# A change to a kernel

A Trainium2 kernel in Tile for eight cores. Each change is traced through the code before it is run; then its result is given, and at the end why.

## The inputs

From the reference program:

~~~python
D_MODEL = 1024
BATCH = 1
SEQ = 1024
DEPTH = 1
D_HEAD = 64
A_WIDTH = D_MODEL // 4
B_HEADS = (D_MODEL // 2) // D_HEAD
B_WIDTH = B_HEADS * D_HEAD
C_WIDTH = D_MODEL // 4
D_MIX = A_WIDTH + B_WIDTH + C_WIDTH
SPLIT_SIZES = (A_WIDTH, A_WIDTH, A_WIDTH,
               B_WIDTH, B_WIDTH, B_WIDTH,
               C_WIDTH, C_WIDTH)
IN_COLS = sum(SPLIT_SIZES)
DILATED_BRANCHES = ((128, 1), (512, 4), (2048, 16))
BLK = 128
NUM_BUCKETS = 32
MAX_DISTANCE = 2048
SHORT_CONV = 3
CONFORMER_CONV = 31
FFN_CONV = 3
D_FF = ((8 * D_MODEL // 3 + 127) // 128) * 128
EPS = 1e-6
NEG = -1e30
kernel_name = 'hybrid_shortconv_dilatedattn_conformer_trunk'
_drawn_inputs = setup_float32
def setup_float32(seed: int = 0) -> dict:
    key = jax.random.key(0)
    ks = jax.random.split(key, 20)
    f32 = jnp.float32
    def nrm(k, shape, scale):
        return jax.random.normal(k, shape, f32) * scale
    return {
        'x': nrm(ks[0], (BATCH, SEQ, D_MODEL), 1.0),
        'norm_mix_g': 1.0 + nrm(ks[1], (DEPTH, D_MODEL), 0.02),
        'w_in': nrm(ks[2], (DEPTH, D_MODEL, IN_COLS), D_MODEL ** -0.5),
        'conv_a_w': nrm(ks[3], (DEPTH, SHORT_CONV, A_WIDTH), SHORT_CONV ** -0.5),
        'conv_c_w': nrm(ks[4], (DEPTH, CONFORMER_CONV, C_WIDTH), CONFORMER_CONV ** -0.5),
        'conv_c_b': nrm(ks[5], (DEPTH, C_WIDTH), 0.02),
        'ln_c_g': 1.0 + nrm(ks[6], (DEPTH, C_WIDTH), 0.02),
        'ln_c_b': nrm(ks[7], (DEPTH, C_WIDTH), 0.02),
        'out_norm_g': 1.0 + nrm(ks[8], (DEPTH, D_MIX), 0.02),
        'w_out': nrm(ks[9], (DEPTH, D_MIX, D_MODEL), D_MIX ** -0.5),
        'norm_ffn_g': 1.0 + nrm(ks[10], (DEPTH, D_MODEL), 0.02),
        'w_up': nrm(ks[11], (DEPTH, D_MODEL, 2 * D_FF), D_MODEL ** -0.5),
        'conv_f_w': nrm(ks[12], (DEPTH, FFN_CONV, 2 * D_FF), FFN_CONV ** -0.5),
        'w_down': nrm(ks[13], (DEPTH, D_FF, D_MODEL), D_FF ** -0.5),
        'rel_bias': nrm(ks[14], (NUM_BUCKETS, B_HEADS), 0.5),
        'final_g': 1.0 + nrm(ks[15], (D_MODEL,), 0.02),
    }
def setup_float32(seed=0):
    import zlib
    import numpy as np
    out = dict(_drawn_inputs(seed))
    spreads = {}
    factors = {'conv_c_b': 3.675,
     'ln_c_g': 5.919,
     'ln_c_b': 7.292,
     'out_norm_g': 3.947,
     'norm_ffn_g': 5.157,
     'final_g': 2.867}
    for name, (base, spread) in spreads.items():
        noise = np.random.default_rng([zlib.crc32(name.encode()), seed]).standard_normal(out[name].shape)
        drawn = base * np.exp(spread * noise) if base else spread * noise
        out[name] = __import__('jax').numpy.asarray(drawn.astype(out[name].dtype))
    for name, factor in factors.items():
        out[name] = (out[name] * factor).astype(out[name].dtype)
    return out
def setup_inputs():
    return {k: jnp.asarray(v).astype(jnp.bfloat16) for k, v in setup_float32(0).items()}
~~~

## The kernel

This version passes the check below. Parts that the changes do not touch are left out, as marked.

~~~python
import math
import ml_dtypes
import numpy as np
import concourse.bass as bass
import concourse.tile as tile
from concourse import mybir
BF = mybir.dt.bfloat16
F32 = mybir.dt.float32
AF = mybir.ActivationFunctionType
ALU = mybir.AluOpType
AX = mybir.AxisListType
NEG = -1e30
EPS = 1e-6
S = 1024
D = 1024
DFF = 2816
L1, L3 = 383, 255
def input_shard_spec():
    return {}
def _bucket(dist):
    d = np.maximum(dist, 1).astype(np.float32)
    large = 16 + (np.log(d / np.float32(16)) / np.float32(math.log(128.0)) * np.float32(16)).astype(np.int32)
    large = np.minimum(large, 31)
    return np.where(dist < 16, dist, large)
def _onehots():
    cols = []
    for dil in (1, 4):
        m = np.arange(L1)
        for rel in (255 - m, m - 127):
            cols.append((rel, (rel >= 0) & (rel <= 128), dil))
    m = np.arange(L1)
    m3 = np.arange(L3)
    for rel in (127 - m3, m3 - 127):
        cols.append((rel, (rel >= 0) & (rel % 2 == 0), 8))
    out = []
    for rel, ok, dil in cols:
        b = _bucket(np.maximum(rel, 0) * dil)
        a = np.zeros((33, rel.size), np.float32)
# ... lines 39 to 43 left out
        out.append(a)
    return out
def _consts():
    ident = np.eye(128, dtype=np.float32)
    p = np.arange(128)
    A2 = np.zeros((128, 4, 128), np.float32)
    for r in range(4):
        A2[p, r, 4 * (p % 32) + r] = 1
    A3 = np.zeros((128, 8, 128), np.float32)
    for i in range(8):
        A3[p, i, 8 * (p % 16) + i] = 1
    m2 = (p[:, None] // 32 == np.arange(4)[None]).astype(np.float32)
    m3 = (p[:, None] // 16 == np.arange(8)[None]).astype(np.float32)
    return np.concatenate(
        [ident, -ident, ident[::-1], A2.reshape(128, -1), A3.reshape(128, -1), m2, m3], axis=1
    ).astype(ml_dtypes.bfloat16)
def kernel(tc, ins, outs):
    nc = tc.nc
    out = outs[0]
    x = ins["x"][0]
    w_in = ins["w_in"][0].rearrange("(k p) n -> p k n", p=128)
    w_out = ins["w_out"][0]
# ... lines 66 to 71 stand in the diff
    hm = np.ones((8, 128), np.float32)
    hm[0] = 0
    hm_t = nc.inline_tensor(hm, name="c_hm")
    scr = nc.dram_tensor("c_scr", [1, ohw], BF)
    I32 = mybir.dt.int32
    pid = nc.sync.partition_id()
    from contextlib import ExitStack
    with ExitStack() as st:
        pool = st.enter_context(tc.sbuf_pool(name="main", bufs=1))
        psum = st.enter_context(tc.psum_pool(name="ps", bufs=6))
        psacc = st.enter_context(tc.psum_pool(name="psacc", bufs=1))
        early_cm = ExitStack()
        early = early_cm.enter_context(tc.sbuf_pool(name="early", bufs=1))
        def PS(shape, dt=F32, name="ps"):
            return psum.tile(shape, dt, name=name, tag="ps")
        rb = pool.tile([33, 1], BF, name="rb")
        nc.vector.memset(rb[32:33, :], 1.0)
        nc.sync.dma_start(out=rb[0:32, :], in_=ins["rel_bias"][:, bass.ds(pid, 1)])
        xts = []
        xT = early.tile([128, 8, 32 + S], BF, name="xT")
        vec = early.tile([70, 128], BF, name="vec")
        vecb = early.tile([24, 128], BF, name="vecb")
        cfl = pool.tile([44, 3, 128], BF, name="cf")
        gb8 = early.tile([8, 64], BF, name="gb8")
        VO = {}
        rows = [0, 0]
        def vrow(eng, which, nm, src, n):
            t = (vec, vecb)[which]
            r = rows[which]
            eng.dma_start(out=t[r : r + n, :], in_=src)
            VO[nm] = (which, r)
            rows[which] += n
        wqkv = early.tile([128, 8, 192], BF, name="wqkv")
        oht = early.tile([33, ohw], BF, name="oht")
        idn = pool.tile([128, 384], BF, name="idn")
        cst = early.tile([128, 1548], BF, name="cst")
        nc.scalar.dma_start(out=oht[:], in_=oh_t[:, :])
        nc.scalar.dma_start(out=idn[:], in_=cst_t[:, 0:384])
        ident = idn[:, 0:128]
# ... lines 111 to 118 left out
        def load_x(i):
            xt = early.tile([128, D], BF, name="xt", tag="xt", bufs=8)
            nc.sync.dma_start(out=xt[:], in_=x[128 * i : 128 * i + 128, :])
            xts.append(xt)
        for i in range(4):
            load_x(i)
        for j in range(3):
            nc.sync.dma_start(
                out=wqkv[:, :, 64 * j : 64 * j + 64],
                in_=w_in[:, :, bass.ds(pid * 64 + 768 + 512 * j, 64)],
            )
        for i in range(4, 8):
            load_x(i)
# ... lines 132 to 138 stand in the diff
        nc.vector.memset(ones[:, 1, :], 1.0 / 512)
        nc.vector.memset(ones[:, 2, :], 1.0 / 1024)
        one1 = pool.tile([128, 1], F32, name="one1")
        nc.vector.memset(one1[:], 1.0)
        nc.gpsimd.memset(xT[:, :, 0:32], 0.0)
        nc.gpsimd.memset(Rr[:, 0:32], 0.0)
        oT = [psacc.tile([128, 512], F32, name=f"oT{i}") for i in range(2)]
# ... lines 146 to 181 stand in the diff
        for kk in range(2):
            nc.sync.dma_start(out=w_a[:, 4 * kk : 4 * kk + 4, :], in_=w_in[:, 4 * kk : 4 * kk + 4, 0:768])
        vrow(nc.sync, 1, "lg", ins["ln_c_g"][0].rearrange("(h p) -> h p", p=128), 2)
        vrow(nc.sync, 1, "lb", ins["ln_c_b"][0].rearrange("(h p) -> h p", p=128), 2)
        nc.sync.dma_start(out=gb8[:], in_=ins["out_norm_g"][0, 256:768].rearrange("(h p) -> h p", p=64))
        dg = early.tile([128, 62, 128], BF, name="dg")
        P1 = early.tile([128, 8, 256], BF, name="P1")
        P2a = early.tile([128, 4, 256], BF, name="P2a")
        P2b = early.tile([128, 4, 128], BF, name="P2b")
        P3 = early.tile([128, 8, 128], BF, name="P3")
        qa = early.tile([65, S], BF, name="qa")
        ka = early.tile([65, S], BF, name="ka")
        vT = early.tile([64, S], BF, name="vT")
        dr = early.tile([65, 1024], F32, name="dr")
        num = early.tile([64, 1024], BF, name="num")
        woa = early.tile([128, 2, D], BF, name="woa")
        wob = early.tile([64, 8, D], BF, name="wob")
        woc = early.tile([128, 2, D], BF, name="woc")
        nc.sync.dma_start(out=wob[:], in_=w_out[256:768, :].rearrange("(k p) n -> p k n", p=64))
        vrow(nc.sync, 1, "goa", ins["out_norm_g"][0, 0:256].rearrange("(h p) -> h p", p=128), 2)
        vrow(nc.sync, 1, "goc", ins["out_norm_g"][0, 768:1024].rearrange("(h p) -> h p", p=128), 2)
# ... lines 203 to 208 left out
        def load_wup(t, c):
# ... lines 210 to 212 left out
            wup.append(t)
# ... lines 214 to 216 left out
        def vtrans(which):
            n = rows[which]
            vps = PS([128, n], BF, name="vps")
            nc.tensor.transpose(vps[:], (vec, vecb)[which][0:n, :], ident[0:n, 0:n])
            nc.vector.tensor_copy(vecT[which][:, 0:n], vps[:])
# ... lines 222 to 228 stand in the diff
        junk = early.tile([128, D], BF, name="junk")
        nc.gpsimd.memset(ka[64:65, :], 1.0)
        def xtile(i):
            tp = PS([128, 8, 128], BF, name="tp")
            for k in range(8):
# ... lines 234 to 244 stand in the diff
                    nc.tensor.matmul(
                        rp[:, j, :],
                        lhsT=rsb[:, w, 4 * n + j : 4 * n + j + 1].to_broadcast([128, 128]),
                        rhs=ident,
                        start=(w == 0),
# ... lines 250 to 287 stand in the diff
            nc.vector.tensor_tensor(hTo[:], hTo[:], ro[:].unsqueeze(1).to_broadcast([128, 8, 160]), op=ALU.mult)
            nc.vector.tensor_copy(xTo[:], xT[:, :, bass.ds(pdve + 30, 130)])
        Vb = []
        for b in range(3):
            vb = early.tile([128, 8, 128], BF, name=f"V{b}")
            nc.gpsimd.memset(vb[:, :, 64:128], 1.0)
            Vb.append(vb)
        def vtrans3(b):
            vp = PS([128, 8, 64], BF, name="vp")
            for i in range(8):
                if b == 0:
                    src = vT[:, 128 * i : 128 * i + 128]
                elif b == 1:
                    r, n = i // 2, i % 2
                    src = vT[:, 512 * n + r : 512 * n + 512 : 4]
                else:
                    src = vT[:, i : 1024 : 8]
                nc.tensor.transpose(vp[:, i, :], src, ident[0:64, 0:64])
            nc.scalar.copy(Vb[b][:, :, 0:64], vp[:])
        u = pool.tile([128, 2, 160], BF, name="u")
        def cproj(h):
            cp = PS([128, 2, 160], name="cp")
            for j in (1, 0):
                for k in range(8):
                    c = 256 * j + 128 * h
# ... lines 313 to 319 stand in the diff
            for j in range(3):
                c = 256 * j + 128 * h
                for k in range(8):
                    nc.tensor.matmul(ap[:, j, :], lhsT=w_a[:, k, c : c + 128], rhs=hTo[:, k, 28:160], start=(k == 0), stop=(k == 7))
            nc.scalar.copy(asb[:, h, :, :], ap[:])
        q64, k64 = qa[0:64, :], ka[0:64, :]
# ... lines 326 to 332 left out
        def score(dst, q, k, bias):
            nc.tensor.matmul(dst, lhsT=q, rhs=k, start=True, stop=False)
            nc.tensor.matmul(dst, lhsT=flip, rhs=bias, start=False, stop=True)
        def rmax(dst, src):
            nc.vector.tensor_reduce(dst, src, axis=AX.X, op=ALU.max)
        def qb(n):
            return q64[:, 128 * n : 128 * n + 128]
        def g1(n):
            sp = PS([128, 2, 256], name="sp")
            for j in range(2):
                score(sp[:, j, :], qb(n + j), k64[:, 128 * (n + j - 1) : 128 * (n + j + 1)], T1)
            rmax(m1[:, n : n + 2], sp[:])
        def g1e():
            sp = PS([128, 512], name="sp")
            score(sp[:, 0:256], qb(7), k64[:, 768:1024], T1)
            score(sp[:, 256:384], qb(0), k64[:, 0:128], T1[:, 128:256])
            rmax(m1[:, 7:8], sp[:, 0:256])
            rmax(m1[:, 0:1], sp[:, 256:384])
        def g2(rr):
            sp = PS([128, 2, 256], name="sp")
            for j in range(2):
                r = 2 * rr + j
                score(sp[:, j, :], q4[:, r, 128:256], k4[:, r, :], T2)
            rmax(m2[:, 1, 2 * rr : 2 * rr + 2], sp[:])
        def g2e():
            sp = PS([128, 4, 128], name="sp")
            for r in range(4):
                score(sp[:, r, :], q4[:, r, 0:128], k4[:, r, 0:128], T2[:, 128:256])
            rmax(m2[:, 0, :], sp[:])
        def g3(h):
            sp = PS([128, 4, 128], name="sp")
            for j in range(4):
# ... lines 365 to 373 stand in the diff
            X2[:],
            m2[:].rearrange("p n r -> p r n").unsqueeze(3).to_broadcast([128, 4, 2, 4]),
# ... lines 376 to 384 stand in the diff
            m3[:].unsqueeze(2).to_broadcast([128, 8, 8]),
# ... lines 386 to 423 stand in the diff
        nc.vector.tensor_copy(gbT[:], gbps[:])
        for h in range(8):
            nc.vector.tensor_scalar(wob[:, h, :], wob[:, h, :], gbT[:, h : h + 1], None, op0=ALU.mult)
        ya = pool.tile([128, 2, 130], BF, name="ya")
        yaf = pool.tile([128, 2, 130], F32, name="yaf")
        for h in range(2):
            ah = pool.tile([128, 132], F32, name=f"ah{h}")
            nc.gpsimd.tensor_tensor(ah[:], asb[:, h, 2, :], asb[:, h, 0, :], op=ALU.mult)
            ta = pool.tile([128, 130], F32, name=f"ta{h}")
            nc.gpsimd.tensor_scalar(ta[:], ah[:, 0:130], V("ca", h), None, op0=ALU.mult)
            for j in (1, 2):
                tb = pool.tile([128, 130], F32, name="tb", tag="tb", bufs=2)
                nc.gpsimd.tensor_scalar(tb[:], ah[:, j : j + 130], V("ca", 2 * j + h), None, op0=ALU.mult)
                nc.gpsimd.tensor_tensor(ta[:], ta[:], tb[:], op=ALU.add)
            nc.gpsimd.tensor_tensor(yaf[:, h, :], asb[:, h, 1, 2:132], ta[:], op=ALU.mult)
        qf4 = qa[:].rearrange("p (s r) -> p r s", r=4)
# ... lines 440 to 523 stand in the diff
                n = 4 * bk + j
                nc.tensor.matmul(rps[:, j, :], lhsT=rdb[:, n : n + 1].to_broadcast([128, 64]), rhs=ident, start=True, stop=True)
            nc.vector.tensor_tensor(
                ysend[:, 4 * bk : 4 * bk + 4, 2:130],
                rps[:],
                num[:, 512 * bk : 512 * bk + 512].rearrange("p (s t) -> p s t", s=4),
# ... lines 530 to 537 stand in the diff
            inc = cc.remote_dma_broadcast_einops(yrecv[:], ysend[:], remote_sem=recv, rearrange="R p S f -> S p R f")
            cc.wait_inc(recv, inc, acquire=[yrecv[:]])
        ones256, ones512, ones1024 = ones[:, 0, :], ones[:, 1, :], ones[:, 2, :]
# ... lines 541 to 587 stand in the diff
            t = late.tile([128, 2, D], BF, name=f"wdn{c}")
            nc.sync.dma_start(out=t[:], in_=w_down[:, 2 * c : 2 * c + 2, :])
# ... lines 590 to 595 stand in the diff
            op = PS([128, nm, 130], name="op")
            for j in range(nm):
                ms = slice(128 * (m0 + j), 128 * (m0 + j) + 128)
                for h in range(2):
                    nc.tensor.matmul(op[:, j, :], lhsT=woa[:, h, ms], rhs=ya[:, h, :], start=(h == 0), stop=False)
                for h in range(2):
                    nc.tensor.matmul(op[:, j, :], lhsT=woc[:, h, ms], rhs=yc[:, h, :], start=False, stop=(h == 1))
            nc.vector.tensor_tensor(x2p[:, m0 : m0 + nm, :], op[:], xTo[:, m0 : m0 + nm, :], op=ALU.add)
        cfps = PS([128, 3, 64], BF, name="cfps")
        for j in range(3):
# ... lines 606 to 618 stand in the diff
            for j in range(nm):
                ms = slice(128 * (m0 + j), 128 * (m0 + j) + 128)
                for h in range(8):
                    nc.tensor.matmul(op[:, j, :], lhsT=wob[:, h, ms], rhs=yrecv[:, h, :], start=(h == 0), stop=(h == 7))
            ob3 = pool.tile([128, nm, 130], F32, name="ob3", tag="ob3", bufs=2)
            nc.vector.tensor_tensor(ob3[:], op[:], rbn[:].unsqueeze(1).to_broadcast([128, nm, 130]), op=ALU.mult)
            ms = slice(m0, m0 + nm)
            nc.vector.tensor_tensor(x2T[:, ms, :], ob3[:], x2p[:, ms, :], op=ALU.add)
# ... lines 627 to 639 stand in the diff
        for h in range(2):
            for k in range(4):
                nc.tensor.matmul(
                    dn[h][:, 128 * k : 128 * k + 128],
                    lhsT=x2T[:, 4 * h + k, 2:130],
                    rhs=ident,
                    start=(k == 0),
                    stop=False,
                    skip_group_check=True,
                )
        def down(m):
            for h in range(2):
                nc.tensor.matmul(
# ... lines 653 to 657 left out
                    skip_group_check=True,
                )
        for m in range(22):
            up = PS([128, 2, 130], name="up")
            cv = []
            for j in range(2):
                for k in range(8):
                    nc.tensor.matmul(up[:, j, :], lhsT=wup[m // 2][:, k, j, 128 * (m % 2) : 128 * (m % 2) + 128], rhs=h2T[:, k, :], start=(k == 0), stop=(k == 7))
                ci = 22 * j + m
                t = wk.tile([128, 128], F32, name=f"t{j}", tag=f"t{j}")
                nc.scalar.activation(t[:], up[:, j, 2:130], AF.Copy, scale=cfT[:, 2, ci : ci + 1])
                for q in (1, 0):
                    nc.vector.scalar_tensor_tensor(
                        t[:], up[:, j, q : q + 128], cfT[:, q, ci : ci + 1], t[:], op0=ALU.mult, op1=ALU.add
                    )
                cv.append(t)
            sg = wk.tile([128, 128], F32, name="sg", tag="sg")
            nc.scalar.activation(sg[:], cv[0][:], AF.Silu)
            nc.gpsimd.tensor_tensor(gT[:, m, :], sg[:], cv[1][:], op=ALU.mult)
            if m >= 6:
                down(m - 6)
        for m in range(16, 22):
            down(m)
        fs = pool.tile([128, 4], F32, name="fs")
        jk = late.tile([128, 512], BF, name="jk")
# ... lines 683 to 689 stand in the diff
                ob[:, 512 * h : 512 * h + 512], dn[h][:], fs[:, 3:4], gfin[:, 512 * h : 512 * h + 512], op0=ALU.mult, op1=ALU.mult
            )
        oall = pool.tile([128, 8, D], BF, name="oall", tag="gather")
        with tc.collective(replica_groups=groups, shared_outs=[oall[:]], sems=1) as cc:
# ... lines 694 to 697 left out
~~~

## The check

Each version is built for the chip and then run in the instruction-level simulator with its race detector on. The run must end, and the outputs must be finite and agree with the reference within bounds. A version can fail by a data race, a semaphore race, a deadlock, NaN or inf, wrong values, a read of memory that it has not written, or a refusal by the build. The simulator fills memory that was never written with NaN and refuses most reads of bytes that still belong to an earlier tile. Tile gives a tile its slot at its first write; tiles of one tag take their slots in the order in which the code first writes them, while other ready work may be reordered; a deadlock over slots is found when the kernel is built. The race detector takes semaphore waits and drains, with what follows from them, as order. Queue order serves between TensorE's matmuls and transposes, except in the row-tile case below; on another engine it does not order a compute instruction's write after an earlier compute instruction's read, whatever the distance. It also counts as data races, when nothing orders them, two engines on one PSUM bank and 32-partition quadrant, reads included; two matmuls from different row tiles of one tiling mode into one bank and quadrant; and two Pool instructions in which different Q7 cores both read or both write the same 16 partitions, the cores being counted from each operand's start partition. A wait on an engine's compute instruction covers its earlier compute instructions. Most reads of SBUF or PSUM bytes last written under another tensor's name are refused, padding included.

## Change 1, to the kernel above

~~~diff
--- before.py
+++ after.py
@@ -66,6 +66,7 @@
     w_up = ins["w_up"][0].rearrange("(k p) n -> p k n", p=128)
     w_down = ins["w_down"][0].rearrange("(k p) n -> p k n", p=128)
     oh = _onehots()
+    oh.append(np.zeros((33, -sum(a.shape[1] for a in oh) % 128), np.float32))
     ohw = sum(a.shape[1] for a in oh)
     oh_t = nc.inline_tensor(np.concatenate(oh, axis=1).astype(ml_dtypes.bfloat16), name="c_oh")
     cst_t = nc.inline_tensor(_consts(), name="c_cst")
@@ -132,7 +133,6 @@
         hmask = pool.tile([128, 1], F32, name="hmask")
         nc.sync.dma_start(out=hmask[:], in_=hm_t[bass.ds(pid, 1), :].rearrange("a p -> p a"))
         Rr = early.tile([128, 32 + S], F32, name="Rr")
-        bvec = early.tile([1, ohw], BF, name="bvec")
         ones = pool.tile([128, 4, 128], BF, name="ones")
         nc.vector.memset(ones[:, 3, :], 1.0)
         nc.vector.memset(ones[:, 0, :], 1.0 / 256)
@@ -146,36 +146,37 @@
         def warm(n):
             for _ in range(n):
                 nc.tensor.matmul(oT[0][:], lhsT=ones[:, 3, :], rhs=ones[:].rearrange("p a b -> p (a b)"), start=True, stop=True, skip_group_check=True)
-        warm(6)
-        def rsq(eng, dst, src, shape, nm, scale=1.0):
-            a = pool.tile(shape, F32, name=nm + "a", tag="rsqa")
-            t = pool.tile(shape, F32, name=nm + "t", tag="rsqt")
-            y = pool.tile(shape, F32, name=nm + "y", tag="rsqy")
-            eng.tensor_scalar(a[:], src, scale, EPS, op0=ALU.mult, op1=ALU.add)
-            eng.tensor_scalar(t[:].bitcast(I32), a[:].bitcast(I32), 1, None, op0=ALU.logical_shift_right)
-            eng.tensor_scalar(y[:].bitcast(I32), t[:].bitcast(I32), -1, 0x5F3759DF, op0=ALU.mult, op1=ALU.add)
-            for it in range(2):
-                eng.tensor_tensor(t[:], y[:], y[:], op=ALU.mult)
-                eng.scalar_tensor_tensor(t[:], t[:], -0.5, a[:], op0=ALU.mult, op1=ALU.mult)
-                eng.scalar_tensor_tensor(dst if it == 1 else y[:], t[:], 1.5, y[:], op0=ALU.add, op1=ALU.mult)
+        cmat = pool.tile([128, 2, 128], BF, name="cmat")
+        nc.gpsimd.memset(cmat[:, 1, :], -1.0 / 256)
+        mhalf = pool.tile([128, 4], F32, name="mhalf")
+        nc.gpsimd.memset(mhalf[:], -0.5)
+        MS = mybir.EngineType
+        ms1 = ExitStack()
+        ms1.enter_context(tc.manual_schedule(engines={MS.PE, MS.Activation, MS.DVE}))
+        warm(4)
         offs = np.cumsum([0] + [a.shape[1] for a in oh])
-        for o in range(0, ohw, 512):
-            n = min(512, ohw - o)
-            bp = PS([1, n], name="bp")
-            nc.tensor.matmul(bp[:], lhsT=rb[:], rhs=oht[:, o : o + n], start=True, stop=True)
-            nc.vector.tensor_copy(bvec[:, o : o + n], bp[:])
-        nc.gpsimd.dma_start(out=scr[:, :], in_=bvec[:])
+        nb = ohw // 128
+        bp = PS([128, nb], name="bp")
+        for b in range(nb):
+            nc.tensor.matmul(bp[:, b : b + 1], lhsT=oht[:, 128 * b : 128 * b + 128], rhs=rb[:], start=True, stop=True)
+        bvt = early.tile([128, nb], BF, name="bvt")
+        nc.vector.tensor_copy(bvt[:], bp[:])
+        bq = PS([nb, 128], BF, name="bq")
+        nc.tensor.transpose(bq[:], bvt[:], ident)
+        bvec = early.tile([nb, 128], BF, name="bvec")
+        nc.vector.tensor_copy(bvec[:], bq[:])
+        nc.gpsimd.dma_start(out=scr[:, :].rearrange("o (b p) -> (o b) p", p=128), in_=bvec[:])
         T12 = early.tile([128, 4, 256], BF, name="T12")
         T33 = early.tile([128, 2, 128], BF, name="T33")
-        nc.gpsimd.dma_start(out=T12[:], in_=bass.AP(scr, 0, [[1, 128], [L1, 4], [1, 256]]))
-        nc.gpsimd.dma_start(out=T33[:], in_=bass.AP(scr, int(offs[4]), [[1, 128], [L3, 2], [1, 128]]))
         T1, TT1, T2, TT2 = (T12[:, i, :] for i in range(4))
         T3, TT3 = (T33[:, i, :] for i in range(2))
         w_c = early.tile([128, 8, 512], BF, name="w_c")
         w_a = early.tile([128, 8, 768], BF, name="w_a")
-        nc.gpsimd.memset(w_c[0:1, 0, 0:1], 0.0)
         for kk in range(2):
             nc.sync.dma_start(out=w_c[:, 4 * kk : 4 * kk + 4, :], in_=w_in[:, 4 * kk : 4 * kk + 4, 2304:2816])
+            if kk == 0:
+                nc.sync.dma_start(out=T12[:], in_=bass.AP(scr, 0, [[1, 128], [L1, 4], [1, 256]]))
+                nc.sync.dma_start(out=T33[:], in_=bass.AP(scr, int(offs[4]), [[1, 128], [L3, 2], [1, 128]]))
         nc.sync.dma_start(out=cst[:], in_=cst_t[:, 384:1932])
         vrow(nc.sync, 1, "ca", ins["conv_a_w"][0].rearrange("j (h p) -> (j h) p", p=128), 6)
         vrow(nc.sync, 1, "cb", ins["conv_c_b"][0].rearrange("(h p) -> h p", p=128), 2)
@@ -222,7 +223,6 @@
         def V(nm, i=0):
             w, r = VO[nm]
             return vecT[w][:, r + i : r + i + 1]
-        vtrans(0)
         ss = pool.tile([128, 8], F32, name="ss")
         rs = pool.tile([128, 8], F32, name="rs")
         rsb = pool.tile([128, 2, 8], BF, name="rsb")
@@ -234,11 +234,13 @@
                 nc.tensor.transpose(tp[:, k, :], xts[i][:, 128 * k : 128 * k + 128], ident)
             nc.scalar.activation(junk[:], xts[i][:], AF.Square, accum_out=ss[:, i : i + 1])
             nc.vector.tensor_copy(xT[:, :, 32 + 128 * i : 160 + 128 * i], tp[:])
+        def rstd(n):
+            g = slice(4 * n, 4 * n + 4)
+            nc.gpsimd.tensor_scalar(rs[:, g], ss[:, g], 1.0 / D, EPS, op0=ALU.mult, op1=ALU.add)
+            nc.gpsimd.tensor_tensor(rs[:, g], rs[:, g], mhalf[:], op=ALU.pow)
+            nc.gpsimd.tensor_copy(rsb[:, 0, g], rs[:, g])
+            nc.gpsimd.tensor_tensor(rsb[:, 1, g], rs[:, g], rsb[:, 0, g], op=ALU.subtract)
         def rows_of_rstd(n):
-            g = slice(4 * n, 4 * n + 4)
-            rsq(nc.vector, rs[:, g], ss[:, g], [128, 4], f"rx{n}", 1.0 / D)
-            nc.vector.tensor_copy(rsb[:, 0, g], rs[:, g])
-            nc.vector.tensor_tensor(rsb[:, 1, g], rs[:, g], rsb[:, 0, g], op=ALU.subtract)
             rp = PS([128, 4, 128], name="rrp")
             for j in range(4):
                 for w in range(2):
@@ -250,38 +252,60 @@
                         stop=(w == 1),
                     )
             nc.scalar.copy(Rr[:, 32 + 512 * n : 544 + 512 * n], rp[:].rearrange("p j q -> p (j q)"))
-        def qkv(n):
+        zps, zvs = {}, {}
+        def zqk(n):
+            xs = slice(32 + 512 * n, 544 + 512 * n)
+            zps[n] = PS([128, 512], name="zqk")
+            for k in range(8):
+                nc.tensor.matmul(zps[n][:], lhsT=wqkv[:, k, 0:128], rhs=xT[:, k, xs], start=(k == 0), stop=(k == 7))
+        def zv(n):
+            xs = slice(32 + 512 * n, 544 + 512 * n)
+            zvs[n] = PS([64, 512], name="zv")
+            for k in range(8):
+                nc.tensor.matmul(zvs[n][:], lhsT=wqkv[:, k, 128:192], rhs=xT[:, k, xs], start=(k == 0), stop=(k == 7))
+        def evac(n):
             sl = slice(512 * n, 512 * n + 512)
             xs = slice(32 + 512 * n, 544 + 512 * n)
-            zp = PS([128, 512], name="zqk")
-            for k in range(8):
-                nc.tensor.matmul(zp[:], lhsT=wqkv[:, k, 0:128], rhs=xT[:, k, xs], start=(k == 0), stop=(k == 7))
-            zv = PS([64, 512], name="zv")
-            for k in range(8):
-                nc.tensor.matmul(zv[:], lhsT=wqkv[:, k, 128:192], rhs=xT[:, k, xs], start=(k == 0), stop=(k == 7))
-                if k == 3:
-                    rows_of_rstd(n)
-            nc.vector.scalar_tensor_tensor(qa[0:64, sl], zp[0:64, :], 0.125, Rr[0:64, xs], op0=ALU.mult, op1=ALU.mult)
-            nc.vector.tensor_tensor(ka[0:64, sl], zp[64:128, :], Rr[64:128, xs], op=ALU.mult)
-            nc.vector.tensor_tensor(vT[:, sl], zv[:], Rr[0:64, xs], op=ALU.mult)
-        for i in range(4):
-            xtile(i)
+            nc.vector.scalar_tensor_tensor(qa[0:64, sl], zps[n][0:64, :], 0.125, Rr[0:64, xs], op0=ALU.mult, op1=ALU.mult)
+            nc.vector.tensor_tensor(ka[0:64, sl], zps[n][64:128, :], Rr[64:128, xs], op=ALU.mult)
+            nc.vector.tensor_tensor(vT[:, sl], zvs[n][:], Rr[0:64, xs], op=ALU.mult)
+        xtile(0)
+        vtrans(0)
+        nc.vector.tensor_scalar(cmat[:, 0, :], ident, -1.0 / 256, None, op0=ALU.add)
         for k in range(8):
             nc.vector.tensor_scalar(wqkv[:, k, :], wqkv[:, k, :], V("g_mix", k), None, op0=ALU.mult)
-        for h in range(2):
-            for j in range(31):
+        for i in range(1, 4):
+            xtile(i)
+        dga = 0
+        def dgs(n):
+            nonlocal dga
+            for i in range(dga, dga + n):
+                h, j = i // 31, i % 31
                 nc.gpsimd.tensor_scalar(dg[:, 2 * j + h, :], ident, V("cc", 2 * j + h), 0.5, op0=ALU.mult, op1=ALU.mult)
+            dga += n
+        dgs(8)
+        rstd(0)
+        dgs(8)
+        zqk(0)
         xtile(4)
-        qkv(0)
-        for i in range(5, 8):
-            xtile(i)
-        qkv(1)
+        xtile(5)
+        zv(0)
+        rows_of_rstd(0)
+        xtile(6)
+        xtile(7)
+        rstd(1)
+        dgs(46)
+        evac(0)
+        zqk(1)
+        rows_of_rstd(1)
+        zv(1)
         pact = nc.scalar.partition_id() * 128
         pdve = nc.vector.partition_id() * 128
         hTo = early.tile([128, 8, 160], BF, name="hTo")
         xTo = pool.tile([128, 8, 130], BF, name="xTo")
         for k in range(8):
             nc.scalar.activation(hTo[:, k, :], xT[:, k, bass.ds(pact, 160)], AF.Copy, scale=V("g_mix", k))
+        evac(1)
         def own():
             ro = pool.tile([128, 160], BF, name="ro")
             nc.vector.tensor_copy(ro[:], Rr[:, bass.ds(pdve, 160)])
@@ -313,7 +337,7 @@
                     nc.tensor.matmul(cp[:, j, :], lhsT=w_c[:, k, c : c + 128], rhs=hTo[:, k, :], start=(k == 0), stop=(k == 7))
             th = pool.tile([128, 160], F32, name=f"sig{h}")
             nc.scalar.activation(th[:], cp[:, 1, :], AF.Tanh, scale=0.5)
-            nc.vector.scalar_tensor_tensor(u[:, h, :], th[:], 1.0, cp[:, 0, :], op0=ALU.add, op1=ALU.mult)
+            return lambda: nc.vector.scalar_tensor_tensor(u[:, h, :], th[:], 1.0, cp[:, 0, :], op0=ALU.add, op1=ALU.mult)
         asb = pool.tile([128, 2, 3, 132], BF, name="asb")
         def aproj(h):
             ap = PS([128, 3, 132], name="ap")
@@ -365,9 +389,18 @@
                 i = 4 * h + j
                 score(sp[:, j, :], q8[:, i, :], k8[:, i, :], T3)
             rmax(m3[:, 4 * h : 4 * h + 4], sp[:])
+        uc = pool.tile([128, 2, 130], BF, name="uc")
+        cps = []
+        def conv(h, lo, hi):
+            if lo == 0:
+                cps.append(PS([128, 130], name="cvp"))
+            for j in range(lo, hi):
+                nc.tensor.matmul(cps[h][:], lhsT=dg[:, 2 * j + h, :], rhs=u[:, h, j : j + 130], start=(j == 0), stop=(j == 30))
+            if hi == 31:
+                nc.scalar.activation(uc[:, h, :], cps[h][:], AF.Identity, bias=V("cb", h))
         g2(0)
+        g2(1)
         own()
-        g2(1)
         g2e()
         X2 = pool.tile([128, 4, 2, 4], BF, name="X2")
         nc.vector.tensor_tensor(
@@ -376,9 +409,9 @@
             mk2.unsqueeze(1).unsqueeze(1).to_broadcast([128, 4, 2, 4]),
             op=ALU.mult,
         )
-        cproj(0)
         g3(0)
         g3(1)
+        u0 = cproj(0)
         X3 = pool.tile([128, 8, 8], BF, name="X3")
         nc.vector.tensor_tensor(
             X3[:],
@@ -386,38 +419,39 @@
             mk3.unsqueeze(1).to_broadcast([128, 8, 8]),
             op=ALU.mult,
         )
-        cproj(1)
         g1(1)
+        u1 = cproj(1)
         g1(3)
+        u0()
+        g1(5)
         aproj(0)
-        g1(5)
         g1e()
+        vtrans(1)
         mp = PS([128, 16], name="mp")
         for r in range(4):
             nc.tensor.matmul(mp[:, 0:8], lhsT=A2[:, r, :], rhs=X2[:, r, :, :], start=(r == 0), stop=(r == 3))
         for i in range(8):
             nc.tensor.matmul(mp[:, 8:16], lhsT=A3[:, i, :], rhs=X3[:, i, :], start=(i == 0), stop=(i == 7))
-        aproj(1)
         mj = pool.tile([128, 8], BF, name="mj")
         nc.vector.tensor_tensor(mj[:], mp[:, 0:8], m1[:], op=ALU.max)
         nc.vector.tensor_tensor(mj[:], mp[:, 8:16], mj[:], op=ALU.max)
+        conv(0, 0, 8)
+        rp = [PS([128, 512], name="rp") for _ in range(2)]
         for n in range(2):
-            rp = PS([128, 512], name="rp")
             for j in range(4):
                 nc.tensor.matmul(
-                    rp[64:65, 128 * j : 128 * j + 128],
+                    rp[n][64:65, 128 * j : 128 * j + 128],
                     lhsT=mj[:, 4 * n + j : 4 * n + j + 1],
                     rhs=negid,
                     start=True,
                     stop=True,
                 )
-            if n == 0:
-                nc.vector.tensor_copy(qa[64:65, 0:512], rp[64:65, :])
-            else:
-                nc.scalar.copy(qa[64:65, 512:1024], rp[64:65, :])
+        nc.vector.tensor_copy(qa[64:65, 0:512], rp[0][64:65, :])
+        nc.scalar.copy(qa[64:65, 512:1024], rp[1][64:65, :])
+        u1()
+        conv(0, 8, 31)
         for b in range(3):
             vtrans3(b)
-        vtrans(1)
         gbps = PS([64, 8], BF, name="gbps")
         nc.tensor.transpose(gbps[:], gb8[:], ident[0:8, 0:8])
         gbT = pool.tile([64, 8], F32, name="gbT")
@@ -440,84 +474,81 @@
         kf4 = ka[:].rearrange("p (s r) -> p r s", r=4)
         qf8 = qa[:].rearrange("p (s r) -> p r s", r=8)
         kf8 = ka[:].rearrange("p (s r) -> p r s", r=8)
-        for kk in range(4):
+        first = [True, True]
+        def pv(bank, dst, v, p, last=False):
+            nc.tensor.matmul(dst, lhsT=v, rhs=p, start=first[bank], stop=last, skip_group_check=True)
+            first[bank] = False
+        o4 = [t[:].rearrange("p (s r) -> p r s", r=4) for t in oT]
+        o8 = [t[:].rearrange("p (s r) -> p r s", r=8) for t in oT]
+        def s1(kk):
             sp = PS([128, 2, 256], name="sp")
             for j in range(2):
                 kb = 2 * kk + j
                 w = 256 if kb < 7 else 128
-                score(
-                    sp[:, j, 0:w],
-                    ka[:, 128 * kb : 128 * kb + 128],
-                    qa[:, 128 * kb : 128 * kb + w],
-                    TT1[:, 0:w],
-                )
+                score(sp[:, j, 0:w], ka[:, 128 * kb : 128 * kb + 128], qa[:, 128 * kb : 128 * kb + w], TT1[:, 0:w])
             if kk < 3:
                 nc.scalar.activation(P1[:, 2 * kk : 2 * kk + 2, :], sp[:], AF.Exp)
             else:
                 nc.scalar.activation(P1[:, 6, :], sp[:, 0, :], AF.Exp)
                 nc.scalar.activation(P1[:, 7, 0:128], sp[:, 1, 0:128], AF.Exp)
-        for rr in range(2):
+        def v1(kk):
+            for kb in (2 * kk, 2 * kk + 1):
+                for j in range(2 if kb < 7 else 1):
+                    q = kb + j
+                    pv(q // 4, oT[q // 4][:, 128 * (q % 4) : 128 * (q % 4) + 128], Vb[0][:, kb, :], P1[:, kb, 128 * j : 128 * j + 128])
+        def s2(rr):
             sp = PS([128, 2, 256], name="sp")
             for j in range(2):
                 r = 2 * rr + j
                 score(sp[:, j, :], kf4[:, r, 0:128], qf4[:, r, :], TT2)
             nc.scalar.activation(P2a[:, 2 * rr : 2 * rr + 2, :], sp[:], AF.Exp)
-        sp = PS([128, 4, 128], name="sp")
-        for r in range(4):
-            score(sp[:, r, :], kf4[:, r, 128:256], qf4[:, r, 128:256], TT2[:, 0:128])
-        nc.scalar.activation(P2b[:], sp[:], AF.Exp)
-        for h in range(2):
+        def v2(rr):
+            for r in (2 * rr, 2 * rr + 1):
+                pv(0, o4[0][:, r, :], Vb[1][:, 2 * r, :], P2a[:, r, 0:128])
+                pv(1, o4[1][:, r, :], Vb[1][:, 2 * r, :], P2a[:, r, 128:256])
+        def s2b():
+            sp = PS([128, 4, 128], name="sp")
+            for r in range(4):
+                score(sp[:, r, :], kf4[:, r, 128:256], qf4[:, r, 128:256], TT2[:, 0:128])
+            nc.scalar.activation(P2b[:], sp[:], AF.Exp)
+        def v2b():
+            for r in range(4):
+                pv(1, o4[1][:, r, :], Vb[1][:, 2 * r + 1, :], P2b[:, r, :])
+        def s3(h):
             sp = PS([128, 4, 128], name="sp")
             for j in range(4):
                 i = 4 * h + j
                 score(sp[:, j, :], kf8[:, i, :], qf8[:, i, :], TT3)
             nc.scalar.activation(P3[:, 4 * h : 4 * h + 4, :], sp[:], AF.Exp)
-        first = [True, True]
-        def pv(bank, dst, v, p, last=False):
-            nc.tensor.matmul(dst, lhsT=v, rhs=p, start=first[bank], stop=last, skip_group_check=True)
-            first[bank] = False
-        for kb in range(8):
-            for j in range(2 if kb < 7 else 1):
-                q = kb + j
-                pv(q // 4, oT[q // 4][:, 128 * (q % 4) : 128 * (q % 4) + 128], Vb[0][:, kb, :], P1[:, kb, 128 * j : 128 * j + 128])
-        o4 = [t[:].rearrange("p (s r) -> p r s", r=4) for t in oT]
-        for r in range(4):
-            pv(0, o4[0][:, r, :], Vb[1][:, 2 * r, :], P2a[:, r, 0:128])
-            pv(1, o4[1][:, r, :], Vb[1][:, 2 * r, :], P2a[:, r, 128:256])
-            pv(1, o4[1][:, r, :], Vb[1][:, 2 * r + 1, :], P2b[:, r, :])
-        o8 = [t[:].rearrange("p (s r) -> p r s", r=8) for t in oT]
-        for bk in range(2):
-            for i in range(8):
-                pv(bk, o8[bk][:, i, :], Vb[2][:, i, :], P3[:, i, 64 * bk : 64 * bk + 64], last=(i == 7))
-        uc = pool.tile([128, 2, 130], BF, name="uc")
-        cps = []
-        def conv(h, lo, hi):
-            if lo == 0:
-                cps.append(PS([128, 130], name="cvp"))
-            for j in range(lo, hi):
-                nc.tensor.matmul(cps[h][:], lhsT=dg[:, 2 * j + h, :], rhs=u[:, h, j : j + 130], start=(j == 0), stop=(j == 30))
-            if hi == 31:
-                nc.scalar.activation(uc[:, h, :], cps[h][:], AF.Identity, bias=V("cb", h))
+        def v3(h):
+            for bk in range(2):
+                for i in range(4 * h, 4 * h + 4):
+                    pv(bk, o8[bk][:, i, :], Vb[2][:, i, :], P3[:, i, 64 * bk : 64 * bk + 64], last=(i == 7))
+        ev = [(s1, v1, 0), (s1, v1, 1), (s1, v1, 2), (s1, v1, 3), (s2, v2, 0), (s2, v2, 1), (lambda _: s2b(), lambda _: v2b(), 0), (s3, v3, 0), (s3, v3, 1)]
+        for i, (a, _, k) in enumerate(ev):
+            a(k)
+            if i >= 2:
+                ev[i - 2][1](ev[i - 2][2])
+        aproj(1)
+        for _, b, k in ev[-2:]:
+            b(k)
         ysend = pool.tile([64, 8, 130], BF, name="ysend")
         yrecv = pool.tile([64, 8, 130], BF, name="yrecv")
         nc.vector.memset(ysend[:, 0, 0:2], 0.0)
         rdb = pool.tile([128, 8], BF, name="rdb")
         dps = PS([128, 8], name="dps")
-        conv(0, 0, 6)
+        nc.vector.tensor_copy(dr[64:65, 0:512], oT[0][64:65, :])
+        nc.scalar.copy(dr[64:65, 512:1024], oT[1][64:65, :])
+        nc.scalar.copy(num[:, 0:512], oT[0][0:64, :])
+        nc.vector.tensor_copy(num[:, 512:1024], oT[1][0:64, :])
+        conv(1, 0, 8)
         for bk in range(2):
-            sl = slice(512 * bk, 512 * bk + 512)
-            if bk == 0:
-                nc.vector.tensor_copy(dr[64:65, sl], oT[bk][64:65, :])
-                nc.vector.tensor_copy(num[:, sl], oT[bk][0:64, :])
-            else:
-                nc.scalar.copy(dr[64:65, sl], oT[bk][64:65, :])
-                nc.scalar.copy(num[:, sl], oT[bk][0:64, :])
             for j in range(4):
                 n = 4 * bk + j
                 nc.tensor.matmul(dps[:, n : n + 1], lhsT=dr[64:65, 128 * n : 128 * n + 128], rhs=one1[64:65, :], start=True, stop=True)
-            with nc.allow_low_precision("the product is rounded to bf16"):
-                nc.vector.reciprocal(rdb[:, 4 * bk : 4 * bk + 4], dps[:, 4 * bk : 4 * bk + 4])
-            conv(0, 6 + 6 * bk, 12 + 6 * bk)
+        with nc.allow_low_precision("the product is rounded to bf16"):
+            nc.vector.reciprocal(rdb[:], dps[:])
+        conv(1, 8, 14)
         for bk in range(2):
             rps = PS([64, 4, 128], name="rps")
             for j in range(4):
@@ -530,8 +561,8 @@
                 op=ALU.mult,
             )
         nc.vector.tensor_copy(ysend[:, 1:8, 0:2], ysend[:, 0:7, 128:130])
-        conv(0, 18, 31)
-        conv(1, 0, 31)
+        conv(1, 14, 31)
+        ms1.close()
         groups = [list(range(8))]
         with tc.collective(replica_groups=groups, shared_outs=[yrecv[:]], sems=1) as cc:
             (recv,) = cc.sems
@@ -541,47 +572,31 @@
         def colsum(dst, lhsT, rhs3, n):
             for h in range(n):
                 nc.tensor.matmul(dst, lhsT=lhsT, rhs=rhs3[:, h, :], start=(h == 0), stop=(h == n - 1))
-        sq3 = pool.tile([128, 2, 130], BF, name="sq3")
-        nc.scalar.activation(sq3[:], yaf[:], AF.Square)
-        vp4 = PS([128, 130], name="vp4")
-        colsum(vp4[:], ones256, sq3, 2)
-        ra = pool.tile([128, 130], F32, name="ra")
-        rsq(nc.vector, ra[:], vp4[:], [128, 130], "ra")
-        for h in range(2):
-            nc.vector.scalar_tensor_tensor(ya[:, h, :], yaf[:, h, :], V("goa", h), ra[:], op0=ALU.mult, op1=ALU.mult)
-        mup = PS([128, 130], name="mup")
-        colsum(mup[:], ones256, uc, 2)
-        du = pool.tile([128, 2, 130], F32, name="du")
-        for h in range(2):
-            nc.vector.scalar_tensor_tensor(du[:, h, :], mup[:], -1.0, uc[:, h, :], op0=ALU.mult, op1=ALU.add)
-        sq2 = pool.tile([128, 2, 130], BF, name="sq2")
-        nc.scalar.activation(sq2[:], du[:], AF.Square)
-        vp2 = PS([128, 130], name="vp2")
-        colsum(vp2[:], ones256, sq2, 2)
-        rc = pool.tile([128, 130], F32, name="rc")
-        rsq(nc.vector, rc[:], vp2[:], [128, 130], "rc")
-        yc = pool.tile([128, 2, 130], BF, name="yc")
-        ec = pool.tile([128, 2, 130], F32, name="ec")
-        for h in range(2):
-            nc.vector.tensor_tensor(du[:, h, :], du[:, h, :], rc[:], op=ALU.mult)
-            nc.vector.tensor_scalar(du[:, h, :], du[:, h, :], V("lg", h), V("lb", h), op0=ALU.mult, op1=ALU.add)
-        nc.scalar.activation(ec[:], du[:], AF.Tanh, scale=0.5)
-        nc.vector.tensor_scalar(ec[:], ec[:], 0.5, 0.5, op0=ALU.mult, op1=ALU.add)
-        nc.vector.tensor_tensor(du[:], ec[:], du[:], op=ALU.mult)
-        nc.scalar.activation(sq2[:], du[:], AF.Square)
-        vp3 = PS([128, 130], name="vp3")
-        colsum(vp3[:], ones256, sq2, 2)
-        rsq(nc.vector, rc[:], vp3[:], [128, 130], "rd")
-        for h in range(2):
-            nc.vector.scalar_tensor_tensor(yc[:, h, :], du[:, h, :], V("goc", h), rc[:], op0=ALU.mult, op1=ALU.mult)
-        sqb = pool.tile([64, 8, 130], BF, name="sqb", tag="sq")
-        nc.vector.tensor_tensor(sqb[:], yrecv[:], yrecv[:], op=ALU.mult)
+        onec = pool.tile([128, 3], BF, name="onec")
+        nc.vector.memset(onec[:, 0:1], 1.0 / 256)
+        nc.vector.memset(onec[:, 1:2], 1.0 / 512)
+        nc.vector.memset(onec[:, 2:3], 1.0 / 1024)
+        mid = pool.tile([2, 2], BF, name="mid")
+        nc.vector.tensor_scalar(mid[:], ident[0:2, 0:2], hmask[0:2, :], None, op0=ALU.mult)
+        def row_rstd(nm, sq, n, col, kp=128, halo=None):
+            st_ = PS([128, 2], name=nm + "s")
+            for c, t in ((0, 2), (1, 0)):
+                for h in range(n):
+                    nc.tensor.matmul(st_[:, c : c + 1], lhsT=sq[:, h, t : t + 128], rhs=onec[0:kp, col : col + 1], start=(h == 0), stop=(h == n - 1))
+            sb_ = pool.tile([128, 2], F32, name=nm + "b")
+            nc.vector.tensor_scalar(sb_[:], st_[:], EPS, None, op0=ALU.add)
+            r_ = pool.tile([128, 2], BF, name=nm + "r")
+            nc.gpsimd.tensor_tensor(r_[:], sb_[:], mhalf[:, 0:2], op=ALU.pow)
+            rp_ = PS([128, 130], name=nm + "p")
+            nc.tensor.matmul(rp_[:, 2:130], lhsT=r_[:, 0:1].to_broadcast([128, 128]), rhs=ident, start=True, stop=True)
+            nc.tensor.matmul(rp_[:, 0:2], lhsT=r_[0:2, 1:2].to_broadcast([2, 128]), rhs=halo if halo is not None else ident[0:2, 0:2], start=True, stop=True)
+            return rp_
         early_cm.close()
         late = st.enter_context(tc.sbuf_pool(name="late", bufs=1, reuse_waits="tile"))
         for c in range(2, 11):
             t = late.tile([128, 8, 2, 256], BF, name=f"wup{c}")
             if c == 4:
-                nc.vector.tensor_copy(t[0:64, 0, 0, 0:1], sqb[:, 0, 0:1])
+                nc.gpsimd.tensor_copy(t[0:64, 0, 0, 0:1], yrecv[:, 0, 0:1])
             load_wup(t, c)
         wdn = []
         for c in range(11):
@@ -590,6 +605,35 @@
             wdn.append(t)
         gfin = late.tile([128, D], BF, name="gfin")
         nc.sync.dma_start(out=gfin[:], in_=ins["final_g"][:].unsqueeze(0).to_broadcast([128, D]))
+        cen = PS([128, 2, 130], name="cen")
+        for h in range(2):
+            for g in range(2):
+                nc.tensor.matmul(cen[:, h, :], lhsT=cmat[:, 0, :] if g == h else cmat[:, 1, :], rhs=uc[:, g, :], start=(g == 0), stop=(g == 1))
+        sq2 = pool.tile([128, 2, 130], BF, name="sq2")
+        nc.scalar.activation(sq2[:], cen[:], AF.Square)
+        du = pool.tile([128, 2, 130], F32, name="du")
+        for h in range(2):
+            nc.vector.tensor_scalar(du[:, h, :], cen[:, h, :], V("lg", h), None, op0=ALU.mult)
+        rc = row_rstd("rc", sq2, 2, 0)
+        nc.vector.tensor_tensor(du[:], du[:], rc[:].unsqueeze(1).to_broadcast([128, 2, 130]), op=ALU.mult)
+        ec = pool.tile([128, 2, 130], F32, name="ec")
+        for h in range(2):
+            nc.vector.tensor_scalar(du[:, h, :], du[:, h, :], V("lb", h), None, op0=ALU.add)
+        nc.scalar.activation(ec[:], du[:], AF.Tanh, scale=0.5)
+        nc.vector.tensor_scalar(ec[:], ec[:], 0.5, 0.5, op0=ALU.mult, op1=ALU.add)
+        nc.vector.tensor_tensor(du[:], ec[:], du[:], op=ALU.mult)
+        nc.scalar.activation(sq2[:], du[:], AF.Square)
+        rd = row_rstd("rd", sq2, 2, 0)
+        yc = pool.tile([128, 2, 130], BF, name="yc")
+        for h in range(2):
+            nc.vector.scalar_tensor_tensor(yc[:, h, :], du[:, h, :], V("goc", h), rd[:], op0=ALU.mult, op1=ALU.mult)
+        sq3 = pool.tile([128, 2, 130], BF, name="sq3")
+        nc.scalar.activation(sq3[:], yaf[:], AF.Square)
+        ra = row_rstd("ra", sq3, 2, 0)
+        for h in range(2):
+            nc.vector.scalar_tensor_tensor(ya[:, h, :], yaf[:, h, :], V("goa", h), ra[:], op0=ALU.mult, op1=ALU.mult)
+        sqb = pool.tile([64, 8, 130], BF, name="sqb", tag="sq")
+        nc.vector.tensor_tensor(sqb[:], yrecv[:], yrecv[:], op=ALU.mult)
         x2p = pool.tile([128, 8, 130], F32, name="x2p")
         for m0 in (0, 3, 6):
             nm = min(3, 8 - m0)
@@ -606,13 +650,12 @@
             nc.tensor.transpose(cfps[:, j, 0:44], cfl[:, j, :], ident[0:44, 0:44])
         cfT = pool.tile([128, 3, 44], F32, name="cfT")
         nc.vector.tensor_copy(cfT[:], cfps[:, :, 0:44])
-        vp5 = PS([128, 130], name="vp5")
-        colsum(vp5[:], ones512[0:64, :], sqb, 8)
+        rb_ = row_rstd("rb", sqb, 8, 1, kp=64)
         rbn = pool.tile([128, 130], F32, name="rbn")
+        nc.scalar.copy(rbn[:], rb_[:])
         x2T = pool.tile([128, 8, 130], BF, name="x2T")
         sqf = pool.tile([128, 8, 130], BF, name="sqf", tag="sq")
         xg = pool.tile([128, 8, 130], BF, name="xg")
-        rsq(nc.vector, rbn[:], vp5[:], [128, 130], "rb")
         for m0 in (0, 3, 6):
             nm = min(3, 8 - m0)
             op = PS([128, nm, 130], name="op")
@@ -627,13 +670,11 @@
             nc.vector.tensor_tensor(sqf[:, ms, :], x2T[:, ms, :], x2T[:, ms, :], op=ALU.mult)
             for j in range(nm):
                 nc.scalar.mul(xg[:, m0 + j, :], x2T[:, m0 + j, :], V("gf", m0 + j))
-        vp6 = PS([128, 130], name="vp6")
-        colsum(vp6[:], ones1024, sqf, 8)
-        rfb = pool.tile([128, 130], BF, name="rfb")
-        rsq(nc.vector, rfb[:], vp6[:], [128, 130], "rf")
-        nc.vector.tensor_scalar(rfb[:, 0:2], rfb[:, 0:2], hmask[:], None, op0=ALU.mult)
+        rf = row_rstd("rf", sqf, 8, 2, halo=mid[:])
         h2T = pool.tile([128, 8, 130], BF, name="h2T")
-        nc.vector.tensor_tensor(h2T[:], xg[:], rfb[:].unsqueeze(1).to_broadcast([128, 8, 130]), op=ALU.mult)
+        for h in range(2):
+            ks = slice(4 * h, 4 * h + 4)
+            nc.vector.tensor_tensor(h2T[:, ks, :], xg[:, ks, :], rf[:].unsqueeze(1).to_broadcast([128, 4, 130]), op=ALU.mult)
         gT = late.tile([128, 22, 128], BF, name="gT")
         dn = [psacc.tile([128, 512], F32, name=f"oT{i}") for i in range(2)]
         wk = st.enter_context(tc.sbuf_pool(name="wk", bufs=4))
@@ -683,7 +724,8 @@
         for h in range(2):
             nc.scalar.activation(jk[:], dn[h][:], AF.Square, accum_out=fs[:, h : h + 1])
         nc.vector.tensor_tensor(fs[:, 2:3], fs[:, 0:1], fs[:, 1:2], op=ALU.add)
-        rsq(nc.vector, fs[:, 3:4], fs[:, 2:3], [128, 1], "fin", 1.0 / D)
+        nc.vector.tensor_scalar(fs[:, 2:3], fs[:, 2:3], 1.0 / D, EPS, op0=ALU.mult, op1=ALU.add)
+        nc.gpsimd.tensor_tensor(fs[:, 3:4], fs[:, 2:3], mhalf[:, 0:1], op=ALU.pow)
         ob = late.tile([128, D], BF, name="ob")
         for h in range(2):
             nc.vector.scalar_tensor_tensor(
~~~

### Trace

1. The hunks, in order.
   - Hunk 1 pads `oh` to a multiple of 128 columns.
   - Hunk 2 drops the one-row `bvec`.
   - Hunk 3 removes `rsq`, adds `cmat` and `mhalf`, opens `manual_schedule` on PE, Activation and DVE, rebuilds the bias vector through `bp`, `bvt`, `bq` and `bvec`, and moves the loads of `T12` and `T33` to the sync queue.
   - Hunks 4 to 6 move `vtrans(0)`, put `rstd` on Pool, and split `qkv` into `zqk`, `zv` and `evac`.
   - Hunk 7 makes `cproj` return a lambda that writes `u`.
   - Hunks 8 to 11 define `conv` earlier and reorder `g2`, `g3`, `g1`, `cproj`, `aproj`, `vtrans(1)` and `rp`. `aproj(1)` leaves its place before `mj`.
   - Hunk 12 interleaves scores with PV, puts `aproj(1)` near the end, and changes `dr`, `num`, `dps` and `conv(1)`.
   - Later hunks replace `rsq` by `row_rstd`, move the norm blocks past the opening of `late`, and use Pool `pow` in the tail.

2. Does the padded bias vector keep its offsets? The widths are 4·383 + 2·255 = 2042, and the pad is 6, so `ohw` = 2048 and `nb` = 16. The pad goes last, so `offs[4]` stays 1532. `T12` reads up to 127 + 3·383 + 255 = 1531, and `T33` up to 1532 + 127 + 255 + 127 = 2041. Block b gives `bp[:, b]`, the transpose gives row b of `bq`, and row b goes to `scr[128b:128b+128]`. First block 0..127, middle block 8 at 1024, last block 15 at 1920..2047: all in order.

3. Could the sync load of `T12` run before the Pool-queue write of `scr`? Both name the tensor `scr`, and the write precedes the read in the code. The DMA page says queue placement orders nothing, so the order has to come from Tile's tracked RAW dependency, which becomes a semaphore wait. The new queue does not alter that.

4. Do in-order PE, ACT and DVE deadlock over the six `ps` slots? The count that matters is tiles written but not yet last read, in code order. Around `xtile(7)` these are `zqk0`, `zv0`, `rrp0`, `tp6` and `tp7`: five. `zqk(1)` can take the sixth, and `evac(0)` stands before it in the code. `rows_of_rstd(0)` needs `rsb`, whose Pool instructions need `ss` from Squares 0..3, all earlier. Slots come from a free pool, so the long-lived `zqk0` holds only its own.

5. Later slots: `cp1` lives from `cproj(1)` to `u1()`. Over it stand `g1(3)`, `g1(5)`, `ap`, `g1e`, `vps`, `mp`, `cps[0]`, `rp[0]` and `rp[1]`. At `rp[1]` the ones still needed are `cp1`, `cps[0]`, `rp[0]` and `rp[1]`, since `mp` was read by the `mj` lines before. That makes four. `conv(0, 0, 8)` reads only `u[:, 0]`, written by `u0()` earlier.

6. `dgs` counts: 8 + 8 + 46 = 62. i = 0 gives index 0, i = 31 gives h = 1, j = 0, index 1, and i = 61 gives index 61. All of `dg` is covered.

7. Now the moved `aproj`. `asb = pool.tile([128, 2, 3, 132], ...)` is written only by `nc.scalar.copy(asb[:, h, :, :], ap[:])` inside `aproj(h)`. Who reads it? The unchanged block after `gbT`, which neither neighbouring hunk touches: `nc.gpsimd.tensor_tensor(ah[:], asb[:, h, 2, :], asb[:, h, 0, :], op=ALU.mult)` and `nc.gpsimd.tensor_tensor(yaf[:, h, :], asb[:, h, 1, 2:132], ta[:], op=ALU.mult)`, for h = 0 and 1.

8. Its position by hand. The new order is `aproj(0)`, `g1e()`, `vtrans(1)`, `mp`, `mj`, `conv(0, 0, 8)`, `rp`, `u1()`, `conv(0, 8, 31)`, `vtrans3`, `gbps`, `gbT`, the `wob` scaling, then the `ya` block, then `qf4`, `kf4`, and the `ev` loop, after which `aproj(1)` stands. The block's line numbers lie between the hunk ending at old line 423 and the one starting at old line 440, so it did not move.

9. First trip, h = 0: `asb[:, 0]` is written by `aproj(0)` earlier. Closed. Second trip, h = 1: `ah1` reads `asb[:, 1, 2, :]` and `asb[:, 1, 0, :]`, for which no write has been traced. Could the scheduler lift `aproj(1)` over it? Tile records dependencies in code order, so the later ACT write is a WAR successor of the Pool reads and waits for them. Each of the three lines of `asb[:, 1]` is therefore read before its only write, on every schedule. Before the change `aproj(1)` followed the `mp` matmuls and preceded the block.

10. What is in those bytes? `asb` has its slot since the write of half 0, but half 1 holds nothing written under that name. Memory never written is NaN. The product goes to `ah1`, `ta1`, `yaf[:, 1]`, then `sq3`, `ra`, both halves of `ya`, and `x2p`, hence every output. The first event is the read itself.

11. The rest, briefly. PV: the first matmul into bank 0 is q = 0 and into bank 1 is q = 4 from kb = 3. `first` is cleared once each, and later column groups find clear bits and overwrite, as the Trainium skill's PSUM page states for `first_mm` over a whole bank.

12. `row_rstd`: column 0 sums tokens 2..129, column 1 tokens 0..127, of which `r_[0:2, 1:2]` are the two halo tokens. `rp_[:, 0:2]` and `rp_[:, 2:130]` are disjoint and nothing accumulates after the second start. Each DVE use has one PSUM tensor input (`rc`, `rd`, `ra`, `rf`), which the PSUM page allows. Pool's `pow` operands `sb_`, `mhalf`, `ss` and `rs` are in SBUF.

13. `cmat`: 1 − 1/256 and −1/256 are exact in bf16, and `cen` is `uc` minus the mean. The `mid` mask multiplies the halo by `hmask`. The bf16 `r_` in `row_rstd` costs up to about 0.4 percent, which is a rounding and not a fault.

14. Weighing: the slot order and the DRAM order close, while the `asb[:, 1]` read is certain on every schedule and comes in the middle of the kernel, before any output exists. If the simulator were to let it pass, the same bytes would appear as NaN in `yaf`. The forecast is a failure first met as a read of memory never written, with NaN as the second reading of the same fault.

Verdict before the run: it reads memory that it has not written, or goes out of bounds (chance of passing: 3 in 100).

### Result

The version read memory that it had not written, or went out of bounds.

~~~text
concourse.bass_interp.WorkerFailure: Worker process crashed during simulation: 1 (exit code 1), 2 (exit code 1), 3 (exit code 1), 4 (exit code 1), 5 (exit code 1), 6 (exit code 1), 7 (exit code 1), 8 (exit code 1)
Worker 1 raised RuntimeError: Attempt to read data for sbuf tensor asb_492 (id: 62) accessed memory that's uninitialized
(The other workers' errors are in this exception's `raised`, and on stderr.)
~~~

## Trying a fix

Steps 7 to 10 found it: the message's `asb_492` is `asb`, and its unwritten bytes are half 1, read by the `ah`/`yaf` block before `aproj(1)`. A repair must put that write first; delaying only the second trip keeps the change's place for `aproj(1)`.

~~~diff
--- before.py
+++ after.py
@@ -461,5 +461,5 @@
         ya = pool.tile([128, 2, 130], BF, name="ya")
         yaf = pool.tile([128, 2, 130], F32, name="yaf")
-        for h in range(2):
+        def amix(h):
             ah = pool.tile([128, 132], F32, name=f"ah{h}")
             nc.gpsimd.tensor_tensor(ah[:], asb[:, h, 2, :], asb[:, h, 0, :], op=ALU.mult)
@@ -471,4 +471,5 @@
                 nc.gpsimd.tensor_tensor(ta[:], ta[:], tb[:], op=ALU.add)
             nc.gpsimd.tensor_tensor(yaf[:, h, :], asb[:, h, 1, 2:132], ta[:], op=ALU.mult)
+        amix(0)
         qf4 = qa[:].rearrange("p (s r) -> p r s", r=4)
         kf4 = ka[:].rearrange("p (s r) -> p r s", r=4)
@@ -531,4 +532,5 @@
                 ev[i - 2][1](ev[i - 2][2])
         aproj(1)
+        amix(1)
         for _, b, k in ev[-2:]:
             b(k)
~~~

`amix(0)` follows `aproj(0)` and `amix(1)` follows `aproj(1)`, so each Pool read has a tracked write before it. The trips share only `tb`, whose two slots turn over on Pool alone, and `yaf` is read first by `sq3`, much later. No PSUM slot is added. What remains is a fault hidden behind this one, in the unrun `row_rstd` tail or in the early pool's changed layout, which seems less likely than a pass. Chance of passing: 77 in 100.

The patched version passed the check.

The pass confirms that the order of `aproj(1)` and its reader was the fault; the patched version was not run on a chip. The patch cures it with no more order than the data needs. Nothing of the change is given up. Putting `aproj(1)` back ahead of the block would also restore the order, but it would take back that part of the change. Hunks that no run tested alone are not proven singly.

## Why change 1 failed

The deciding rule is that the simulator refuses most reads of bytes never written, and the message itself states it of this one; that no schedule can reverse the two comes from the code order that Tile keeps between conflicting accesses. Before the change, `aproj(1)` stood after the `mp` matmuls, ahead of the whole block, and that placing alone protected the second trip.

On a chip. The refusal is the simulator's: by the code, a run without it would multiply whatever those SBUF bytes held into `yaf[:, 1]`, then through `ra` into both halves of `ya` and the outputs (not run).

The trace in hindsight. The forecast was right, and by the real cause. Steps 7 to 10 decided it, and they hold. Recounted: 4·383 + 2·255 = 2042, pad 6, 16 blocks, last `T12` index 1531, last `T33` index 2041, 62 `dg` entries; all hold. Step 1 misnumbers two groups of hunks: the reordering of `g2` to `rp` is hunks 8 to 10, and the hunk that interleaves scores with PV and places `aproj(1)` is hunk 11, not 12. Step 4's five is too high by its own measure: the copies that read `rrp0` and `tp6` stand before `xtile(7)` in the code, so only `zqk0`, `zv0` and `tp7` are still needed there. Step 12 lists `ss` among the `pow` operands, though only the `tensor_scalar` before the `pow` reads it. None of these touches the verdict. Steps 4 and 5 sampled the slots only at two points; the patched version, which keeps that order, passed the check and so settles the deadlock doubt, as it does those on `scr` order, `row_rstd` and `cmat`. No second fault showed. Step 8 inferred the reader's place from hunk boundaries, soundly.

To carry over. When a change moves a call that writes part of a tile, look for every reader of that part, in the unchanged lines between the hunks too, and check each read, trip by trip in a loop, against the new place of its writer.
